# A change to a kernel

A Trainium2 kernel in raw Bass. Each change is traced through the code before it is run; then its result is given, and at the end why.

## The inputs

From the reference program:

~~~python
D_MODEL = 1024
BATCH = 1
SEQ = 1024
DEPTH = 1
D_MIX = D_MODEL
D_SGU = D_MIX // 2
SGU_GROUPS = 4
SGU_GROUP_DIM = D_SGU // SGU_GROUPS
CHUNK = 128
N_HEADS = 8
HEAD_DIM = (D_MIX - D_SGU) // N_HEADS
N_KV_HEADS = 2
GQA_GROUP = N_HEADS // N_KV_HEADS
ROT_DIM = HEAD_DIM // 4
ROPE_THETA = 500000.0
IDX_HEADS = 8
IDX_DIM = 64
TOPK_MAX = 256
Q_BLOCK = 128
D_FF = 4 * D_MODEL
EPS = 1e-6
COL_SIZES = (D_SGU, D_SGU,
             N_HEADS * HEAD_DIM,
             N_KV_HEADS * HEAD_DIM,
             N_KV_HEADS * HEAD_DIM,
             IDX_HEADS * IDX_DIM,
             IDX_DIM,
             IDX_HEADS)
D_IN = sum(COL_SIZES)
_first_inputs = first_inputs
_narrow_inputs = first_inputs
RWKV_WIDTH = D_MODEL // 2
RWKV_HEAD = 64
RWKV_HEADS = RWKV_WIDTH // RWKV_HEAD
DECAY_LORA = 64
AAA_LORA = 64
GATE_LORA = 128
LNX_EPS = 64e-5
DECAY_SCALE = math.exp(-0.5)
SSM_WIDTH = D_MODEL // 2
SSM_GROUP = 16
SSM_GROUPS = SSM_WIDTH // SSM_GROUP
SSM_STATE = 64
def setup_inputs(seed=0):
    out = dict(first_inputs(seed))
    for name, value in second_inputs(seed + 1).items():
        if name != "x":
            out[name + "_2"] = value
    return out
def setup_inputs(seed=0):
    import zlib
    import numpy as np
    out = dict(_drawn_inputs(seed))
    spreads = {}
    factors = {}
    for name, (base, spread) in spreads.items():
        noise = np.random.default_rng([zlib.crc32(name.encode()), seed]).standard_normal(out[name].shape)
        drawn = base * np.exp(spread * noise) if base else spread * noise
        out[name] = __import__('jax').numpy.asarray(drawn.astype(out[name].dtype))
    for name, factor in factors.items():
        out[name] = (out[name] * factor).astype(out[name].dtype)
    return out
~~~

## The kernel

This version passes the check below. Parts that the changes do not touch are left out, as marked.

~~~python
from contextlib import ExitStack
import numpy as np
import concourse.bass as bass
from concourse import mybir
P = 128
S = 1024
D = 1024
HALF = 512
KT = D // P
NT = S // P
D_SGU = 512
HEADS = 8
HD = 64
TOPK = 256
D_FF = 4096
FT = D_FF // P
W2 = 512
WT = W2 // P
CH = 64
SHIFT_TILES = 14
GATE_TILES = 16
SSM_TILES = 16
# ... lines 23 to 61 left out
        self.sem = ctx.enter_context(nc.semaphore(name))
        self.n = 0
class Core:
    def __init__(self, nc, ctx, dram):
        self.nc, self.ctx, self.dram = nc, ctx, dram
        self.names, self.shared = {}, {}
        self.ring_order, self.ring_turn = [], 0
        self.psum = ctx.enter_context(nc.psum_tensor("psum", [P, 8, HALF], F32))
# ... lines 70 to 73 left out
        self.silu_c = self.sbuf(ctx, "silu_c", [P, KT])
        self.setup = self.flag("setup_loaded")
        self.slab_loaded = [self.flag(f"slab_loaded_{i}") for i in range(RING)]
        self.slab_used = self.flag("slab_used")
# ... lines 78 to 97 left out
    def sbuf(self, ctx, name, shape, dt=F32):
        n = self.names[name] = self.names.get(name, 0) + 1
        return ctx.enter_context(self.nc.sbuf_tensor(name if n == 1 else f"{name}_{n}", shape, dt))
# ... lines 101 to 111 left out
    def col(self, name, t=0, n=1):
        at = COL_AT[name][0] + t
        return self.cols[:, at:at + n]
# ... lines 115 to 117 left out
class Chain:
    def __init__(self, eng, of):
        self.eng, self.of, self.n = eng, of, of.n
    def step(self, ins):
        ins.then_inc(self.of.sem, 1)
        self.n += 1
        return self.n
    def wait(self, n=None):
        self.eng.wait_ge(self.of.sem, self.n if n is None else n)
# ... lines 127 to 143 left out
    K.setup.n = 32
def split(dve, chain, x, high, low):
    sem, value = chain
    dve.tensor_copy(high, x).then_inc(sem, 1)
    dve.wait_ge(sem, value)
    return dve.tensor_tensor(out=low, in0=x, in1=high.bitcast(F32), op=ALU.subtract)
def round_tile(act, K, k, x, high):
    act.activation(high[:, k, :], x[:, k, :], ACT.Copy).then_inc(K.tile_high.sem, 1)
def rest_of_tile(dve, K, high0, k, x, high, low):
    dve.wait_ge(K.tile_high.sem, high0 + k + 1)
    dve.tensor_tensor(out=low[:, k, :], in0=x[:, k, :], in1=high[:, k, :].bitcast(F32), op=ALU.subtract) \
        .then_inc(K.tile_split.sem, 1)
# ... lines 156 to 166 left out
def dense(nc, K, weights, n_tiles, kg, kt, rhs, width, step, on="scalar", post=None, parts=None, to_split=None,
# ... lines 168 to 177 left out
    psum = K.psum
    ahead, after = K.turn_of_ring()
# ... lines 180 to 189 left out
    with ExitStack() as ctx:
# ... lines 191 to 195 left out
        def _(sp):
# ... lines 197 to 208 left out
            for to, of in side or []:
                sp.dma_start(to, of).then_inc(K.load_done.sem, 16)
# ... lines 211 to 221 left out
        def _(pe):
            def tile(i, j):
                pe.wait_ge(K.acc_free.sem, i * un + (accfree0 + j + 1))
                for g in range(kg):
# ... lines 226 to 232 left out
                    for k in range(kt):
# ... lines 234 to 237 left out
                        if parts:
                            high, low = tiles_of(parts[0]), tiles_of(parts[1])
# ... lines 240 to 307 left out
def rms_norm(nc, K, ctx, src, tiles, out, gain, bias=None, add=None, size=None, eps="eps",
             side=None, store=None):
# ... lines 310 to 390 left out
def move(nc, K, pairs):
    with nc.Block() as block:
        @block.sync
        def _(sp):
            for to, of in pairs:
                sp.dma_start(to, of).then_inc(K.load_done.sem, 16)
# ... lines 397 to 415 left out
def opening(nc, K, x, of, cos, sin, room):
    LATER = 2 * KT
    psum = K.psum
    with ExitStack() as ctx:
        silu_c = K.silu_c
# ... lines 421 to 428 left out
        _, after = K.turn_of_ring()
        at = {}
        with nc.Block() as block:
            @block.sync
            def _(sp):
                sp.dma_start(pos_i[:], K.dram["positions"].broadcast_to([P, S])).then_inc(K.load_done.sem, 16)
                for half in range(2):
                    tiles = slice(4 * half, 4 * half + 4)
                    sp.dma_start(x[:, tiles, :], of[:, tiles, :]).then_inc(landed[half].sem, 16)
# ... lines 438 to 496 left out
            def _(act):
# ... lines 498 to 500 left out
                act.activation(silu_c[:], K.col("c", 0, KT), ACT.Silu).then_inc(K.act_done.sem, 1)
# ... lines 502 to 507 left out
                act.activation(root, psum[:, 4:6, :].rearrange("p b f -> p (b f)"), ACT.Ln, scale=1.0 / D,
                               bias=K.col("eps")).then_inc(K.root_ready.sem, 1)
# ... lines 510 to 521 left out
def rotated_product(nc, K, x, parts, rot, cos, sin, room, val, w_idx):
    N = 10
    weights = K.dram["w_rot"]
    high, low = parts
    psum = K.psum
    used0, loaded0 = K.slab_used.n + RING, [f.n for f in K.slab_loaded]
    ahead, after = K.turn_of_ring()
    assert ahead
    with ExitStack() as ctx:
# ... lines 531 to 539 left out
        high0, split0, tile0, xhigh0, kept0 = K.slab_high.n, K.slab_split.n, K.tile_split.n, K.tile_high.n, K.acc_free.n + 2
# ... lines 541 to 546 left out
        with nc.Block() as block:
# ... lines 548 to 602 left out
            def _(act):
                for k in range(KT):
                    round_tile(act, K, k, x, high)
                for t in range(N):
# ... lines 607 to 609 left out
                    act.activation(rot[:, t, :], two(2 * (t % 2)), ACT.Copy).then_inc(K.acc_free.sem, 1)
# ... lines 611 to 682 left out
        psum = K.psum
# ... lines 684 to 738 left out
def select_and_gate(nc, K, parts, zu, zv, score, bits, rot, found):
    high, low = parts
    PER, TILES = 2, len(SCORED)
    ours, theirs = slice(SIGNED, TILES), slice(0, SIGNED)
    slabs = 2 * RING
    ahead, after = K.turn_of_ring()
    assert ahead
    with ExitStack() as ctx:
# ... lines 747 to 770 left out
        with nc.Block() as block:
# ... lines 772 to 781 left out
            def _(pe):
# ... lines 783 to 816 left out
                pe.wait_ge(normed, NT)
# ... lines 818 to 825 left out
            def _(act):
                def split_high(s):
# ... lines 828 to 831 left out
                    act.activation(w_high[:, s % 2, :], K.ring[:, slot, :], ACT.Copy).then_inc(slab_high, 1)
# ... lines 833 to 837 left out
                def square(n):
                    act.wait_ge(token_gelued, n + 1)
                    if n:
                        act.wait_ge(squared, n)
                    for g in range(4):
                        ins = act.activation(scrap[:, g * P:(g + 1) * P], zv[:, n, g * P:(g + 1) * P], ACT.Square,
                                             accum_out=ms[:, n, g:g + 1])
                    ins.then_inc(squared, 1)
                def gelu(n):
                    act.activation(zv[:, n, :], K.psum[:, n, :], ACT.Gelu_apprx_tanh).then_inc(token_gelued, 1)
                def scale(n):
# ... lines 849 to 851 left out
                    ins.then_inc(normed, 1)
# ... lines 853 to 863 left out
                for i in range(31):
# ... lines 865 to 886 left out
                    if i == 18:
                        act.wait_ge(squared, NT)
                        act.activation(ms[:], ms[:], ACT.Sqrt, scale=1.0 / P, bias=K.col("eps")).then_inc(root_made, 1)
# ... lines 890 to 1029 left out
def attend(nc, K, rot, val, never, found, out, gated):
# ... lines 1031 to 1037 left out
    bank_of = {step: n for n, step in enumerate(banks)}
    last_bank = [max(n for n, (of, _) in enumerate(banks) if of == i) for i in range(len(steps))]
    with ExitStack() as ctx:
# ... lines 1041 to 1045 left out
        low = K.sbuf(ctx, "minus_max", [P, 2, HEADS])
# ... lines 1047 to 1057 left out
        psum = K.psum
# ... lines 1059 to 1083 left out
        with nc.Block() as block:
# ... lines 1085 to 1173 left out
            def _(act):
# ... lines 1175 to 1183 left out
                def evict(a):
                    act.wait_ge(pv_ready, a + 1)
                    act.activation(y_t[:, a % 2, :], psum[:, VALUES + a % 2, :], ACT.Copy).then_inc(y_evicted, 1)
# ... lines 1187 to 1195 left out
                act.activation(gated_root, psum[:, VALUES:VALUES + 2, :].rearrange("p b f -> p (b f)"), ACT.Ln,
                               scale=1.0 / D_SGU, bias=K.col("eps")).then_inc(gated_rooted.sem, 1)
                act.wait_ge(gated_rooted.sem, gated_rooted.n + 1)
                act.activation(gated_root, gated_root, ACT.Exp, scale=-0.5).then_inc(gated_rooted.sem, 1)
                for i in range(len(steps) + 16):
                    if i < len(steps):
                        exponentials(i)
                    for n in copies_of(i - 2, 1):
                        to, of = turned_bank(n)
                        wait_turned(act, n)
                        act.activation(to, of, ACT.Copy).then_inc(p_copied_odd, 1)
# ... lines 1207 to 1211 left out
            def _(dve):
# ... lines 1213 to 1234 left out
                def mask(i):
# ... lines 1236 to 1242 left out
                    dve.tensor_tensor_reduce(out=logit[:, i % COPIES, 0:n], in0=keys(LOGITS + 2 * (i % 2), n),
                                             in1=never[:, score_at(b):score_at(b + 1)], scale=-HD ** -0.5,
                                             scalar=3.0e38, op0=ALU.add, op1=ALU.min,
                                             accum_out=low[:, a % 2, u:u + 1]).then_inc(logits_masked, 1)
# ... lines 1247 to 1278 left out
                for i in range(len(steps) + 18):
# ... lines 1280 to 1283 left out
                    for n in copies_of(i - 2, 0):
                        to, of = turned_bank(n)
                        wait_turned(dve, n)
                        dve.tensor_copy(to, of).then_inc(p_copied_even, 1)
# ... lines 1288 to 1300 left out
def mix_and_ffn(nc, K, x, room, hid_b, weights, x_from, w_up, w_down, gain, bias, first, x_dram, out=None):
    OUTS, PER, PAIR, MIX = 4, 2, 2 * FT, 2 * KT
    total = MIX + 2 * PAIR
    ahead, after = K.turn_of_ring()
    assert ahead
    halves = (slice(0, HALF), slice(HALF, S))
# ... lines 1307 to 1310 left out
    root_x, given = room[:, 7, :], room[:, 7, :]
    tmps = [room[:, 5, HALF:S], room[:, 5, 0:HALF]]
    psum = K.psum
    used0, loaded0 = K.slab_used.n + RING, [f.n for f in K.slab_loaded]
    ones = K.const("ones")
    if first:
        SQUARES = [("PE", KT), ("DVE", KT), ("DVE", KT), ("DVE", KT), ("DVE", OUTS), ("PE", OUTS), ("PE", KT)]
        X2_0, X2_1, O_0, X3_0, O_1, O_1E, X3_1 = range(7)
# ... lines 1319 to 1321 left out
    begin, takers, counts = [], [], {"PE": 0, "DVE": 0}
# ... lines 1323 to 1328 left out
    with ExitStack() as ctx:
# ... lines 1330 to 1357 left out
        def bank_of(half, g):
            return OUTS * (g if half == 0 else 1 - g)
# ... lines 1360 to 1365 left out
        with nc.Block() as block:
            @block.sync
            def _(sp):
                def load(n):
                    i = (n - MIX) % PAIR
                    of = weights[n % KT] if n < MIX else w_up[i] if i < FT else w_down[i - FT]
                    sp.wait_ge(w_split.sem, w_split.n + n - RING + 1)
                    sp.dma_start(K.ring[:, n % RING, :], of).then_inc(K.slab_loaded[n % RING].sem, 16)
                sp.dma_start(x[:, :, halves[0]], x_from[:, :, halves[0]]).then_inc(K.load_done.sem, 16)
                load(RING)
                sp.dma_start(x[:, :, halves[1]], x_from[:, :, halves[1]]).then_inc(residual_late.sem, 16)
                for n in range(RING + 1, MIX + PAIR + FT):
                    load(n)
                if first:
                    sp.wait_ge(added.sem, added0 + 3 * KT)
                    sp.dma_start(x_dram[:, :, halves[0]], x[:, :, halves[0]]).then_inc(stored.sem, 16)
                for n in range(MIX + PAIR + FT, total):
                    load(n)
                    if not first and n == MIX + PAIR + FT + 8:
                        for t in range(KT):
                            sp.wait_ge(scaled.sem, scaled.n + t + 1)
                            sp.dma_start(out[:, t, halves[0]], o[:, t, :]).then_inc(K.store_done.sem, 16)
                prefetch(sp, K, after, K.slab_used.n, total)
                for t in range(KT):
                    if first:
                        sp.wait_ge(added.sem, added0 + 3 * KT + t + 1)
                        sp.dma_start(x_dram[:, t, halves[1]], x[:, t, halves[1]]).then_inc(stored.sem, 16)
                    else:
                        sp.wait_ge(scaled.sem, scaled.n + KT + t + 1)
                        sp.dma_start(out[:, t, halves[1]], o[:, t, :]).then_inc(K.store_done.sem, 16)
# ... lines 1396 to 1400 left out
            def _(pe):
                def sum_of(bank, of, of_squares=None, begins=True, ends=True):
                    return pe.matmul(psum[:, bank, :], ones, of, start=begins, stop=ends)
                def mix(half, t, inside=None):
# ... lines 1405 to 1409 left out
                    for k in range(KT):
# ... lines 1411 to 1413 left out
                        high, low = source[half]
# ... lines 1415 to 1420 left out
                def sum_given(half):
                    pe.wait_ge(mix_added.sem, mix_added.n + KT * (half + 1))
                    sum_of(6 + half, given[:, halves[half]]).then_inc(summed.sem, 1)
                def sum_first_x(tiles):
                    for t in tiles:
                        pe.wait_ge(sq_made.sem, sq_made.n + begin[X2_0] + t + 1)
                        sum_of(0, o[:, t, :], begins=t == 0, ends=t == KT - 1).then_inc(sq_summed.sem, 1)
                def sum_squares(bank, group, begins=True):
                    many = SQUARES[group][1]
                    for i in range(many):
                        j = begin[group] + i
                        pe.wait_ge(sq_made.sem, sq_made.n + j + 1)
# ... lines 1433 to 1448 left out
                def down(half, q):
                    n, g, s = of_down(half, q), q // (FT // PER), q % (FT // PER)
                    pe.wait_ge(w_split.sem, w_split.n + n + 1)
                    for kk in range(PER):
                        pe.wait_ge(x_split.sem, x_split.n + half * 2 * FT + PER * q + kk + 1)
                        for t in range(OUTS):
                            at = slice((kk * OUTS + t) * P, (kk * OUTS + t + 1) * P)
                            for m, (w, h) in enumerate(((w_high, x_high), (w_high, x_low), (w_low, x_high))):
                                mm = pe.matmul(psum[:, bank_of(half, g) + t, :], w[:, n % 2, at], h[:, kk, :],
# ... lines 1458 to 1478 left out
                evicted = o_evicted if first else added
                pe.wait_ge(evicted.sem, evicted.n + OUTS)
# ... lines 1481 to 1492 left out
                pe.wait_ge(evicted.sem, evicted.n + 2 * OUTS)
# ... lines 1494 to 1496 left out
                pe.wait_ge(evicted.sem, evicted.n + 3 * OUTS)
                if first:
                    pe.wait_ge(acc_added.sem, acc_added.n + 3 * KT + OUTS)
                    sum_of(4, acc, ends=False)
                    sum_squares(4, O_1E, begins=False)
                    sum_squares(5, X3_1)
                else:
                    pe.wait_ge(acc_added.sem, acc_added.n + KT + OUTS)
# ... lines 1505 to 1507 left out
            def _(act):
                def relu(half, f):
                    wait_used(act, of_up(half, f))
                    if half:
                        act.wait_ge(x_split.sem, x_split.n + FT + f + 1)
                    bank = (4 if half == 0 else 0) + f % 2
                    act.activation(hid(f), psum[:, bank, :], ACT.Relu).then_inc(relu_done.sem, 1)
                def square(j, of):
                    if j >= 2:
                        wait_taken(act, j - 2)
                    act.activation(sq[:, j % 2, :], of, ACT.Square).then_inc(sq_made.sem, 1)
# ... lines 1519 to 1527 stand in the diff
                        act.activation(to, psum[:, bank, :], ACT.Ln, scale=1.0 / D, bias=K.col("eps")) \
                            .then_inc(log_made.sem, 1)
                    act.wait_ge(log_made.sem, log_made.n + len(logs))
                    for to, _ in pairs:
                        act.activation(to, to, ACT.Exp, scale=-0.5).then_inc(root_made.sem, 1)
                def evict(half, g):
                    wait_used(act, of_down(half, (g + 1) * (FT // PER) - 1))
                    for t in range(OUTS):
                        act.activation(o[:, g * OUTS + t, :], psum[:, bank_of(half, g) + t, :], ACT.Copy) \
                            .then_inc(o_evicted.sem, 1)
                def round_source(half, k):
                    act.activation(source[half][0][:, k, :], room[:, k, halves[half]], ACT.Copy).then_inc(pair_rounded.sem, 1)
                def round_w(n):
# ... lines 1541 to 1543 left out
                    act.activation(w_high[:, n % 2, :], K.ring[:, n % RING, :], ACT.Copy).then_inc(w_rounded.sem, 1)
                def square_output(i):
# ... lines 1546 to 1548 left out
                    if first:
                        wait_used(act, i)
                        act.activation(hid_b[:, 2 * t + half, :], mix_bank(i), ACT.Copy)
                        of = mix_bank(i)
                    else:
                        act.wait_ge(added.sem, added.n + i + 1)
                        of = x[:, t, halves[half]]
                    act.activation(msq[:, i % 2, :], of, ACT.Square).then_inc(mix_squared.sem, 1)
                def square_first_x(t):
                    act.wait_ge(added.sem, added0 + t + 1)
                    act.activation(o[:, t, :], x[:, t, halves[0]], ACT.Square).then_inc(sq_made.sem, 1)
                def round_h(k):
                    act.wait_ge(tmp_made.sem, tmp_made.n + scaled_once + k + 1)
                    if bias is None:
                        ins = act.activation(pair_high[:, k, :], tmps[k % 2], ACT.Copy)
# ... lines 1564 to 1568 left out
                for i in range(MIX):
# ... lines 1570 to 1577 left out
                    if i == KT:
                        act.wait_ge(summed.sem, summed.n + 1)
                        root(((root_o if first else root_x)[:, halves[0]], 6))
# ... lines 1581 to 1583 left out
                    if first and i == 13:
                        act.wait_ge(sq_summed.sem, sq_summed.n + KT)
                        root((root_x[:, halves[0]], 0))
# ... lines 1587 to 1597 left out
                for f in range(FT):
                    relu(0, f)
                    if f == 1:
                        act.wait_ge(summed.sem, summed.n + 2)
                        root(((root_o if first else root_x)[:, halves[1]], 7))
                    if first and 4 <= f < 4 + KT:
                        square_x(X2_1, 1, f - 4, KT + f - 4 + 1)
                    if first and f == 16:
                        act.wait_ge(summed.sem, summed.n + 3)
                        root((root_x[:, halves[1]], 7))
                if first:
                    evict(0, 0)
                    evict(0, 1)
                for f in range(FT):
# ... lines 1612 to 1618 stand in the diff
                    if first and 17 <= f < 17 + KT:
                        square_x(X3_0, 0, f - 17, 2 * KT + f - 17 + 1)
                    if first and f == 29:
                        act.wait_ge(summed.sem, summed.n + 5)
                        root((root_x[:, halves[0]], 3))
                    if not first and 6 <= f < 6 + KT:
                        square_x(Y_0, 0, f - 6, f - 6 + 1)
                    if not first and f == 18:
                        act.wait_ge(summed.sem, summed.n + 3)
                        root((root_x[:, halves[0]], 2))
                if first:
                    act.wait_ge(added.sem, added0 + 3 * KT)
# ... lines 1631 to 1650 stand in the diff
                    for t in range(OUTS):
# ... lines 1652 to 1657 stand in the diff
            def _(dve):
                def split_w(n):
                    dve.wait_ge(K.slab_loaded[n % RING].sem, loaded0[n % RING] + 16 * (n // RING + 1))
                    if n >= 2:
                        wait_used(dve, n - 2)
# ... lines 1663 to 1666 left out
                def split_hidden(half, i):
# ... lines 1668 to 1676 left out
                    dve.tensor_tensor(out=x_low[:, kk, :], in0=hid(i % FT), in1=x_high[:, kk, :].bitcast(F32),
                                      op=ALU.subtract).then_inc(x_split.sem, 1)
                def square(half, f):
                    dve.wait_ge(relu_done.sem, relu_done.n + half * FT + f + 1)
                    dve.tensor_tensor(out=hid(f), in0=hid(f), in1=hid(f), op=ALU.mult).then_inc(hid_squared.sem, 1)
                def wait_root(count):
                    dve.wait_ge(root_made.sem, root_made.n + count)
# ... lines 1684 to 1690 left out
                def add_scaled(half, t, of, column, count):
                    wait_read()
                    step(dve.scalar_tensor_tensor(out=tmp, in0=of, scalar=K.mod[:, column + t:column + t + 1],
                                                  in1=root_o[:, halves[half]], op0=ALU.mult, op1=ALU.mult))
                    dve.wait_ge(tmp_made.sem, tmp_made.n + made[0])
                    to = x[:, t, halves[half]]
                    dve.tensor_tensor(out=to, in0=to, in1=tmp, op=ALU.add).then_inc(added.sem, 1)
                    last_read[:] = [added, added0 - added.n + count + 1]
                def add_square(group, i):
                    j = begin[group] + i
                    dve.wait_ge(sq_made.sem, sq_made.n + j + 1)
# ... lines 1702 to 1706 left out
                def scale_h(half, k):
                    wait_read()
                    step(dve.scalar_tensor_tensor(out=tmp, in0=x[:, k, halves[half]], scalar=gain(k),
                                                  in1=root_x[:, halves[half]], op0=ALU.mult, op1=ALU.mult))
# ... lines 1711 to 1721 left out
                def add_output(half, g, t):
                    wait_used(dve, of_down(half, (g + 1) * (FT // PER) - 1))
                    to = x[:, g * OUTS + t, halves[half]]
# ... lines 1725 to 1736 left out
                def rest_of_source(half, k):
                    high, low = source[half]
# ... lines 1739 to 1741 left out
                def add_to_x(i):
                    half, t = i // KT, i % KT
                    if t == 0:
                        landed, of = ((K.load_done, load0), (residual_late, residual_late.n))[half]
                        dve.wait_ge(landed.sem, of + 16)
# ... lines 1747 to 1749 left out
                def add_output_square(i):
                    of, to = msq[:, i % 2, :], given[:, halves[i // KT]]
                    dve.wait_ge(mix_squared.sem, mix_squared.n + i + 1)
                    if i % KT == 0:
                        dve.tensor_copy(to, of).then_inc(mix_added.sem, 1)
                    else:
                        dve.wait_ge(mix_added.sem, mix_added.n + i)
                        dve.tensor_tensor(out=to, in0=to, in1=of, op=ALU.add).then_inc(mix_added.sem, 1)
# ... lines 1758 to 1770 left out
                def rest_of_first_h(k):
                    dve.wait_ge(pair_rounded.sem, rounded0 + k + 1)
                    high = pair_high[:, k, :].bitcast(F32)
# ... lines 1774 to 1821 left out
                for f in range(FT):
                    split_w(of_up(0, f + 1))
                    if f >= 1:
                        square(0, f - 1)
# ... lines 1826 to 1828 left out
                    if first and 3 <= f < 3 + KT:
                        add_scaled(1, f - 3, hid_b[:, 2 * (f - 3) + 1, :], 16, KT + f - 3)
# ... lines 1831 to 1834 left out
                square(0, FT - 1)
                for q in range(FT):
# ... lines 1837 to 1851 left out
                    if not first and 17 <= q < 17 + OUTS:
                        add_output(0, 0, q - 17)
                for f in range(FT):
                    split_w(of_up(1, f + 1))
                    if f >= 1:
                        square(1, f - 1)
                    if first:
                        if 3 <= f < 3 + KT:
                            add_square(O_0, f - 3)
# ... lines 1861 to 1866 left out
                    else:
                        if 1 <= f < 1 + OUTS:
# ... lines 1869 to 1877 left out
                square(1, FT - 1)
                for q in range(FT):
# ... lines 1880 to 1882 left out
                    if first and 20 <= q < 20 + OUTS:
                        add_square(O_1, q - 20)
                    if not first and 22 <= q < 22 + OUTS:
                        add_square(Y_1, q - 22)
                    if q + 1 < FT:
                        split_hidden(1, PER * (q + 1) + 1)
                    if not first and 17 <= q < 17 + OUTS:
# ... lines 1890 to 1904 stand in the diff
                    wait_root(4)
                    for t in range(KT):
                        write_out(1, t)
# ... lines 1908 to 1914 stand in the diff
                    (K.load_done, 16)):
        f.n += many
    K.slab_used.n += total
    for f in K.slab_loaded:
        f.n += 16 * (total // RING)
# ... lines 1920 to 1922 left out
R_AT = {}
_n = 0
for _name, _k in R_CONSTS:
    R_AT[_name] = (_n, _k)
    _n += _k
# ... lines 1928 to 1934 stand in the diff
    N = SHIFT_TILES + GATE_TILES
    psum = K.psum
    used0, loaded0 = K.slab_used.n + RING, [f.n for f in K.slab_loaded]
    high0, split0, tile0, xhigh0 = K.slab_high.n, K.slab_split.n, K.tile_split.n, K.tile_high.n
    free0, mixed0, load0 = K.acc_free.n + 2, K.posted.n + 2, K.load_done.n
    pe_sem, act_sem, dve_sem = K.pe_done.sem, K.act_done.sem, K.dve_done.sem
    pe0, act0, dve0 = K.pe_done.n, K.act_done.n, K.dve_done.n
    ahead, after = K.turn_of_ring()
# ... lines 1943 to 1946 left out
    for j in range(WT):
        PE_EVENTS += [("rates", j, 0), ("rates", j, 1), ("sums", j, 0), ("sums", j, 1), ("bonus", j, 0), ("bonus", j, 1)]
        ACT_EVENTS += [("rate", j, 0), ("a", j, 0), ("rate", j, 1), ("a", j, 1), ("square", j, 0), ("square", j, 1)]
# ... lines 1950 to 1961 left out
    with ExitStack() as ctx:
# ... lines 1963 to 1974 left out
        M, B = SSM_TILES, BLOCK
        dt, are, small, em, theta, turns, cos, sin, half, t0, t1, nr, ar, ai, rden, cr, ci = (
            buf(n, (P, M)) for n in (
                "dt", "are", "dt_are", "expm1", "theta", "theta_turns", "cos_theta", "sin_theta", "sin_half", "s5_t0",
                "s5_t1", "nr", "abar_re", "abar_im", "rden", "coef_re", "coef_im"))
# ... lines 1980 to 1983 left out
        a_im = K.col("a_im", 0, M)
# ... lines 1985 to 1999 left out
        win_dram, table_dram, q_dram, lag_dram = s5_dram
# ... lines 2001 to 2030 left out
        with nc.Block() as block:
            @block.vector
            def _(dve):
# ... lines 2034 to 2062 left out
                    done(("before", j, g), dve.tensor_tensor(out=tmp[:, g, :], in0=run[:, g, :], in1=rate[:, g, :],
                                                             op=ALU.subtract))
# ... lines 2065 to 2223 left out
                def add_skip(g):
                    dve.wait_ge(stage_copied.sem, stage_copied.n + 8 + 4 * (g + 1))
                    first = turned_stage[0:16].rearrange("p n (s f) -> p (n s) f", f=P)[:, :, 0:16]
                    dve.tensor_tensor(out=first, in0=first, in1=skip_at[:, g], op=ALU.add).then_inc(skip_added.sem, 1)
                done("one_less", dve.tensor_scalar(one_less[:], K.col("mu", 0, SHIFT_TILES), -1.0, 1.0, op0=ALU.mult,
# ... lines 2229 to 2235 stand in the diff
                    if n + 2 < N:
                        split_w(n + 2)
                    j, i = steps_of(n)
                    if i == 1:
# ... lines 2240 to 2279 left out
            def _(sp):
# ... lines 2281 to 2289 left out
                def store_part(j, g, c, of, signal):
                    sp.dma_start(parts_dram[4 * g:4 * g + 4, :, c, j, :].rearrange("n p t -> p n t"),
                                 of.rearrange("p (n t) -> p n t", t=P)).then_inc(signal.sem, 16)
# ... lines 2293 to 2331 left out
                for n in range(N):
# ... lines 2333 to 2344 left out
                    if n >= SHIFT_TILES:
                        t = n - SHIFT_TILES
                        sp.wait_ge(K.acc_free.sem, free0 + n + 1)
                        sp.dma_start(gate_dram[t], stage(t)).then_inc(gates_stored[t % 2].sem, 16)
# ... lines 2349 to 2371 left out
            def _(pe):
# ... lines 2373 to 2399 left out
                def sums(j, g):
                    pe.wait_ge(act_sem, act_at["square", j, g])
# ... lines 2402 to 2452 left out
            def _(act):
# ... lines 2454 to 2476 left out
                def copy_gate(j, g):
                    act.wait_ge(pe_sem, pe_at["gate", j, g])
                    done(("gate", j, g), act.activation(gate[:, j, at(g)], psum[:, 4 + (2 * j + g) % 4, :], ACT.Copy))
                def drain(j, g):
# ... lines 2481 to 2483 left out
                    done(("rate", j, g), act.activation(rate[:, g, :], psum[:, 4, :], ACT.Sigmoid, bias=K.col("w0", j)))
                    done(("a", j, g), act.activation(a[:, g, :], psum[:, 5, :], ACT.Sigmoid, bias=K.col("a0", j)))
                def square(j, g):
                    act.wait_ge(dve_sem, dve_at["kk", j, g])
                    if j:
                        act.wait_ge(early[g].sem, early0[g] + EARLY * j)
                    done(("square", j, g), act.activation(norm[:, g, :], kk[:, g, :], ACT.Square))
                def exps(j, g):
                    act.wait_ge(dve_sem, dve_at["before", j, g])
# ... lines 2493 to 2501 left out
                def invert(j):
                    for g in range(2):
                        act.wait_ge(dve_sem, dve_at["guard", j, g])
                        done(("log", j, g), act.activation(norm[:, g, :], norm[:, g, :], ACT.Ln))
                    for g in range(2):
                        act.wait_ge(act_sem, act_at["log", j, g])
                        done(("inverse", j, g), act.activation(norm[:, g, :], norm[:, g, :], ACT.Exp, scale=-0.5))
                def left(j, g):
# ... lines 2510 to 2516 stand in the diff
                        done(name, act.activation(x[:], x[:], ACT.Sin))
                    done("exp_small", act.activation(t0[:], small[:], ACT.Exp))
                def copy_stage(turn, ready, rows):
                    act.wait_ge(ready[0].sem, ready[0].n + ready[1])
                    if turn:
                        act.wait_ge(stage_stored.sem, stage_stored.n + 16 * turn)
                    for four in range(4):
                        act.activation(turned_stage[rows, four, :], psum[rows, 4 + four, :], ACT.Copy) \
                            .then_inc(stage_copied.sem, 1)
                act.wait_ge(dve_sem, dve_at["one_less"])
                for n in range(N):
                    keep(n)
                    if n == 16:
                        done("dt", act.activation(dt[:], K.col("log_dt", 0, M), ACT.Exp))
# ... lines 2531 to 2551 left out
                    if n >= 3 and j < WT:
                        if i == 0:
                            drain(j, 0)
                        if i == 1:
                            drain(j, 1)
                            square(j, 0)
                            square(j, 1)
# ... lines 2559 to 2572 left out
def rwkv_chunks(nc, K, parts_dram, con, decay, y, bonus, gate, room, more_room, u_tokens, u_dram):
    H, LEVELS = HEADS, 4
    with ExitStack() as ctx:
# ... lines 2576 to 2595 left out
        parts = room.rearrange("p a s -> p (a s)")[:, 0:2 * N_PARTS * W2] \
# ... lines 2597 to 2600 left out
        low = buf("a_low", (P, H, CH))
# ... lines 2602 to 2621 left out
        psum = K.psum
# ... lines 2623 to 2629 left out
        def bank_heads(bank, n=HD):
# ... lines 2631 to 2635 left out
        with nc.Block() as block:
            @block.sync
            def _(sp):
                sp.dma_start(parts[:, 0, 0:BETA_END], parts_dram[0, :, 0:BETA_END]).then_inc(loaded_even, 16)
                sp.dma_start(parts[:, 0, BETA_END:], parts_dram[0, :, BETA_END:]).then_inc(first_ends.sem, 16)
                for n in range(1, NT):
                    if n >= 2:
                        sp.wait_ge(rho_made, n - 1)
                    sp.dma_start(parts[:, n % 2], parts_dram[n]).then_inc(loaded[n % 2], 16)
# ... lines 2645 to 2898 left out
            def _(act):
                def copy_turned(n, m):
                    of = psum[:, 4 + m, :]
# ... lines 2902 to 2908 left out
                def copy_right_v(n):
                    act.wait_ge(bv_ready, n + 1)
                    act.activation(right[:, :, 1, :], bank_heads(4), ACT.Copy).then_inc(bv_copied, 1)
                def copy_w(n, lv):
                    act.wait_ge(w_ready, LEVELS * n + lv + 1)
                    act.activation(flat(W), psum[:, 0, :], ACT.Copy).then_inc(w_copied, 1)
                def copy_x(n, k):
                    x, ready, done, bank = ((x0, x0_ready, x0_copied, 0), (x1, x1_ready, x1_copied, 2))[k]
                    for q in range(2):
                        act.wait_ge(ready, 2 * n + q + 1)
                        act.activation(x[:, 4 * q:4 * q + 4].rearrange("p h a d -> p (h a d)"), psum[:, bank + q, :],
                                       ACT.Copy).then_inc(done, 1)
# ... lines 2921 to 2924 left out
                def copy_inside(n):
                    for c in range(2):
                        act.wait_ge(inside_ready, 2 * n + c + 1)
                        act.activation(y[:, :, n * P + c * CH:n * P + (c + 1) * CH],
                                       bank_heads((7, 4)[c])[:, 0:WT, :], ACT.Copy).then_inc(inside_copied, 1)
                def square(n):
                    act.wait_ge(centred, n + 1)
                    if n:
                        act.wait_ge(var_ready, n)
                    act.activation(sq[:].rearrange("p (j t) -> p j t", j=WT), y[:, :, tokens(n)], ACT.Square) \
                        .then_inc(squared, 1)
                def copy_variance(n):
                    act.wait_ge(var_ready, n + 1)
                    if n:
                        act.wait_ge(normed, n)
# ... lines 2940 to 2973 left out
            def _(dve):
# ... lines 2975 to 3041 left out
                def norm(n):
# ... lines 3043 to 3055 left out
                    dve.tensor_tensor(out=at, in0=at, in1=gate[:, :, tokens(n)], op=ALU.mult).then_inc(normed, 1)
# ... lines 3057 to 3098 left out
            def _(pool):
# ... lines 3100 to 3122 left out
                def shift_bonus(n):
                    if n:
                        pool.wait_ge(normed, n)
# ... lines 3126 to 3142 left out
def u2_tokens(nc, K, parts, room, con, decay, decay_dram):
    high, low = parts
    used0, loaded0 = K.slab_used.n, [f.n for f in K.slab_loaded]
    ahead, after = K.turn_of_ring()
# ... lines 3147 to 3210 left out
def rwkv_output(nc, K, out, y, parts, g_a, gate_dram, s5, s5_dram, u_dram):
# ... lines 3212 to 3215 left out
    high, low = parts
    psum = K.psum
    used0, loaded0 = K.slab_used.n + RING, [f.n for f in K.slab_loaded]
    high0, split0, tile0, xhigh0 = K.slab_high.n, K.slab_split.n, K.tile_split.n, K.tile_high.n
    free0, gated0, load0, pool0 = K.acc_free.n + 2, K.posted.n + 2, K.load_done.n, K.pool_done.n
    ahead, after = K.turn_of_ring()
    assert ahead
    LOADS = 4 + 2 * B
    with ExitStack() as ctx:
# ... lines 3225 to 3232 left out
        with nc.Block() as block:
            @block.sync
            def _(sp):
                for half in range(2):
                    tiles = slice(4 * half, 4 * half + 4)
                    sp.dma_start(g_a[:, tiles, :], gate_dram[tiles].rearrange("t p s -> p t s")).then_inc(landed[half].sem, 16)
# ... lines 3239 to 3305 left out
def ssm_blocks(nc, K, s5, u, y):
    mag, table, q, win_t, toeplitz = s5
    N, B, QUADS = SSM_TILES, BLOCK, SSM_TILES // 4
    psum = K.psum
    with ExitStack() as ctx:
# ... lines 3311 to 3322 left out
        with nc.Block() as block:
# ... lines 3324 to 3362 left out
            def _(pe):
# ... lines 3364 to 3402 left out
                def turn_y(four):
                    pe.wait_ge(out_copied, 2 * four + 2)
                    for half in range(2):
                        if four:
                            pe.wait_ge(y_made, 2 * (four - 1) + half + 1)
                        for i in range(4):
                            of = y_tok[:, four % 2, 4 * half + i].rearrange("p s g c -> p (s g c)")
# ... lines 3410 to 3425 left out
            def _(act):
# ... lines 3427 to 3431 left out
                def copy_out(four):
# ... lines 3433 to 3435 left out
                    for g in range(2):
                        act.activation(y_tok[:, four % 2, :, :, g, :].rearrange("p m s c -> p s m c"),
                                       psum[:, 4 + g, :].rearrange("p (s m c) -> p s m c", s=4, m=B), ACT.Copy) \
# ... lines 3439 to 3451 left out
def combine(nc, K, ya, yb, ys, gate, gate_dram):
    dram = K.dram
    with ExitStack() as ctx:
# ... lines 3455 to 3458 left out
        parts = K.pair(ctx, "ys", [P, WT, S])
# ... lines 3460 to 3468 left out
        dense(nc, K, dram["w_glu"][0:KT], KT, 1, WT, None, S,
              lambda eng, acc, t, j: eng.activation(yb[:, bass.ds(t, 1), :], acc, ACT.Identity, bias=bias(t, 0)),
              parts=parts, to_split=ys, side=[(gate[:], gate_dram)])
        dense(nc, K, dram["w_glu"][KT:2 * KT], KT, 1, WT, None, S,
              lambda eng, acc, t, j: eng.activation(stage[:, j], acc, ACT.Sigmoid, bias=bias(t, 1)), post=mix,
              parts=parts)
def build(nc, dram):
    with ExitStack() as ctx:
        K = Core(nc, ctx, dram)
        full, narrow = KT * P, WT * P
        K.ring_order = [
            (dram["w_ada"], full), (dram["w_rot"], full), (dram["w_v"], full),
            (dram["w_out"], full), ([dram["w_shift"][t] for t in SHIFT_ORDER], full), (dram["w_u2"], full),
            (dram["w_rwkv_proj"], narrow), (dram["w_glu"][0:KT], narrow), (dram["w_glu"][KT:2 * KT], narrow),
            (dram["w_out2"], full),
        ]
        load_setup(nc, K)
        x_t = dram["x"].rearrange("(t p) s -> p t s", p=P)
        merged = K.sbuf(ctx, "merged", [P, KT, S])
        with ExitStack() as proj:
# ... lines 3489 to 3494 left out
            zu = merged[:, 0:4, :]
            zv = merged[:, 4:8, :].rearrange("p t (a f) -> p (t a) f", f=D_SGU)
            with ExitStack() as inner:
                parts = K.pair(inner, "h", [P, KT, S])
                with ExitStack() as angles:
                    cos = K.sbuf(angles, "cos", [P, S])
                    sin = K.sbuf(angles, "sin", [P, S])
                    opening(nc, K, merged, x_t, cos, sin, rot)
                    rotated_product(nc, K, merged, parts, rot, cos, sin, score, val, w_idx)
                index_scores(nc, K, rot, w_idx, score, bits)
# ... lines 3505 to 3510 stand in the diff
            mix_and_ffn(nc, K, x2, merged, o, dram["w_out"], x_t, dram["w_ff1"], dram["w_ff2"], lambda t: K.mod[:, 32 + t:33 + t],
                      lambda t: K.mod[:, 24 + t:25 + t], True, x3, lambda t: K.col("norm1_g", t))
        parts_dram = nc.dram_tensor("rwkv_parts", (NT, P, N_PARTS, WT, P), F32).ap()
        decay_dram = nc.dram_tensor("rwkv_decay", (HD, HEADS, S // CH), F32).ap()
        u_dram = nc.dram_tensor("ssm_inputs", (P, BLOCK * W2), F32).ap()
        gate_dram = nc.dram_tensor("ssm_gate_dram", (GATE_TILES, P, S), F32).ap()
# ... lines 3517 to 3527 stand in the diff
            u2_tokens(nc, K, parts, u_tokens, con, decay, decay_dram)
        with ExitStack() as sm:
            y = K.sbuf(sm, "y", [P, WT, S])
            with ExitStack() as rw:
                M = SSM_TILES
# ... lines 3533 to 3537 left out
                s5 = (mag[:], table, q, win_t, toeplitz)
                room = s5_room[:, 0:KT * S].rearrange("p (t s) -> p t s", t=KT)
                rwkv_chunks(nc, K, parts_dram, con, decay, y, bonus, gate, room, s5_room[:, KT * S:KT * S + 8 * HALF],
                            u_tokens[:].rearrange("p t s -> p (t s)"), u_dram)
                with ExitStack() as inner:
                    g_a = K.sbuf(inner, "g_a", [P, KT, S])
                    rwkv_output(nc, K, merged, y, K.pair(inner, "y", [P, WT, S]), g_a, gate_dram, s5, s5_dram, u_dram)
# ... lines 3545 to 3547 left out
            combine(nc, K, merged, yb, y, g_b, gate_dram[KT:2 * KT].rearrange("t p s -> p t s"))
        with ExitStack() as last:
            x4 = K.sbuf(last, "x4", [P, KT, S])
            hidden = K.sbuf(last, "hidden_upper", [P, FT // 2, HALF])
            mix_and_ffn(nc, K, x4, merged, hidden, dram["w_out2"], x3, dram["w_ff_up"], dram["w_ff_down"],
                      lambda t: K.col("norm2_g", t), None, False, None, dram["out"].rearrange("(t p) s -> p t s", p=P))
# ... lines 3554 to 3668 left out
~~~

## The check

Each version is built for the chip and then run in the instruction-level simulator with its race detector on. The run must end, and the outputs must be finite and agree with the reference within bounds. A version can fail by a data race, a semaphore race, a deadlock, NaN or inf, wrong values, a read of memory that it has not written, or a refusal by the build. The simulator fills memory that was never written with NaN and refuses most reads of bytes that still belong to an earlier tile.

## Change 1, to the kernel above

~~~diff
--- before.py
+++ after.py
@@ -1519,9 +1519,11 @@
                 def square_x(group, half, t, count, first_tile=0):
                     act.wait_ge(added.sem, added0 + count)
                     square(begin[group] + t - first_tile, x[:, t, halves[half]])
-                def square_o(group, i, t):
-                    square(begin[group] + i, o[:, t, :])
+                def square_o(group, i, of):
+                    square(begin[group] + i, of)
                 logs = []
+                def load_log_table(n):
+                    act.activation(K.silu_c[:, n:n + 1], K.col("eps"), ACT.Ln)
                 def root(*pairs):
                     for to, bank in pairs:
                         logs.append(to)
@@ -1612,7 +1614,7 @@
                     relu(1, f)
                     if first and f < KT:
                         act.wait_ge(o_evicted.sem, o_evicted.n + f + 1)
-                        square_o(O_0, f, f)
+                        square_o(O_0, f, o[:, f, :])
                     if first and f == 12:
                         act.wait_ge(summed.sem, summed.n + 4)
                         root((root_o[:, halves[0]], 2))
@@ -1631,20 +1633,16 @@
                     evict(1, 0)
                     for t in range(OUTS):
                         act.wait_ge(o_evicted.sem, o_evicted.n + 2 * OUTS + t + 1)
-                        square_o(O_1, t, t)
+                        square_o(O_1, t, o[:, t, :])
                     wait_used(act, of_down(1, FT - 1))
                     for t in range(OUTS):
-                        if t % 2 == 0:
-                            act.activation(o[:, OUTS + t, :], psum[:, bank_of(1, 1) + t, :], ACT.Copy) \
-                                .then_inc(o_evicted.sem, 1)
-                            act.wait_ge(o_evicted.sem, o_evicted.n + 3 * OUTS + t // 2 + 1)
-                        else:
-                            act.wait_ge(o_evicted_dve.sem, o_evicted_dve.n + t // 2 + 1)
-                        square_o(O_1E, t, OUTS + t)
+                        square_o(O_1E, t, psum[:, bank_of(1, 1) + t, :])
+                    load_log_table(0)
                     act.wait_ge(sq_summed.sem, sq_summed.n + KT + OUTS)
                     root((root_o[:, halves[1]], 4))
                     for t in range(KT):
                         square_x(X3_1, 1, t, 3 * KT + t + 1)
+                    load_log_table(1)
                     act.wait_ge(sq_summed.sem, sq_summed.n + 2 * KT + OUTS)
                     root((root_x[:, halves[1]], 5))
                 else:
@@ -1652,6 +1650,7 @@
                         square_x(Y_1, 1, t, KT + t + 1)
                     for t in range(OUTS):
                         square_x(Y_1E, 1, OUTS + t, KT + OUTS + t + 1, OUTS)
+                    load_log_table(2)
                     act.wait_ge(sq_summed.sem, sq_summed.n + OUTS)
                     root((root_x[:, halves[1]], 4))
             @block.vector
@@ -1890,15 +1889,22 @@
                         add_output(1, 0, q - 17)
                 if first:
                     wait_used(dve, of_down(1, FT - 1))
-                    for t in (1, 3):
+                    for t in range(OUTS):
                         dve.tensor_copy(o[:, OUTS + t, :], psum[:, bank_of(1, 1) + t, :]).then_inc(o_evicted_dve.sem, 1)
+                    def normed(half, t):
+                        dve.scalar_tensor_tensor(out=hid_b[:, 2 * t + half, :], in0=x[:, t, halves[half]], scalar=out(t),
+                                                 in1=root_x[:, halves[half]], op0=ALU.mult, op1=ALU.mult)
+                    dve.wait_ge(x_split.sem, x_split.n + 2 * PAIR)
+                    wait_root(6)
+                    for t in range(KT):
+                        normed(0, t)
+                    dve.wait_ge(o_evicted_dve.sem, o_evicted_dve.n + OUTS)
                     wait_root(7)
                     for t in range(KT):
                         add_scaled(1, t, o[:, t, :], 40, 3 * KT + t)
                     wait_root(8)
                     for t in range(KT):
-                        dve.scalar_tensor_tensor(out=room[:, t, :], in0=x[:, t, :], scalar=out(t), in1=root_x,
-                                                 op0=ALU.mult, op1=ALU.mult)
+                        normed(1, t)
                 else:
                     for t in range(OUTS):
                         add_output(1, 1, t)
@@ -1908,7 +1914,7 @@
     for f, many in ((w_rounded, total), (w_split, total), (x_rounded, 2 * PAIR), (x_split, 2 * PAIR), (pair_rounded, MIX + 2 * KT),
                     (pair_split, MIX + 2 * KT), (relu_done, 2 * FT), (hid_squared, 2 * FT), (first_half_used, 2 * FT),
                     (sq_made, len(takers)), (acc_added, counts["DVE"]), (sq_summed, counts["PE"]), (tmp_made, made[0]),
-                    (o_evicted, 3 * OUTS + 2 if first else 0), (o_evicted_dve, 2 if first else 0),
+                    (o_evicted, 3 * OUTS if first else 0), (o_evicted_dve, OUTS if first else 0),
                     (summed, 5 if first else 3), (root_made, 8 if first else 4), (log_made, 8 if first else 4),
                     (added, 4 * KT if first else MIX + 2 * KT), (stored, 16 * (1 + KT) if first else 0),
                     (scaled, 0 if first else 2 * KT), (mix_squared, MIX), (mix_added, MIX), (residual_late, 16),
@@ -1928,7 +1934,7 @@
 N_R = _n
 ALPHA, RHO, BETA, KAPPA, BETA_END, KAPPA_END, V_PART, N_PARTS = 0, 1, 2, 3, 4, 5, 6, 7
 SHIFT_ORDER = (13, 12) + tuple(first + j for j in range(WT) for first in (0, 4, 8))
-def shift_and_features(nc, K, h, parts, parts_dram, decay_dram, gate_dram, mag, s5_dram):
+def shift_and_features(nc, K, normed, h, parts, parts_dram, decay_dram, gate_dram, mag, s5_dram):
     dram = K.dram
     high, low = parts
     gate, bonus = h[:, 0:WT, :], h[:, WT:2 * WT, :]
@@ -2229,7 +2235,7 @@
                                                    op1=ALU.add))
                 split_w(0)
                 for k in range(KT):
-                    rest_of_tile(dve, K, xhigh0, k, h, high, low)
+                    rest_of_tile(dve, K, xhigh0, k, normed, high, low)
                 split_w(1)
                 dve.wait_ge(K.load_done.sem, load0 + 32)
                 for n in range(N):
@@ -2510,7 +2516,7 @@
                     act.wait_ge(dve_sem, dve_at["left", j, g])
                     done(("left", j, g), act.activation(e1[:, g, :], run[:, g, :], ACT.Exp, scale=-DECAY_SCALE))
                 for k in range(KT):
-                    round_tile(act, K, k, h, high)
+                    round_tile(act, K, k, normed, high)
                 def angles():
                     act.wait_ge(dve_sem, made["angles"])
                     for name, x in (("sin", sin), ("cos", cos), ("half", half)):
@@ -3505,6 +3511,7 @@
                 select_and_gate(nc, K, parts, zu, zv, score, bits, rot, found)
             attend(nc, K, rot, val, score, found, merged[:, 4:8, :], merged[:, 0:4, :])
         x3 = nc.dram_tensor("x3", (P, KT, S), F32).ap()
+        mag = K.sbuf(ctx, "magnitude", [P, SSM_TILES])
         with ExitStack() as mid:
             x2 = K.sbuf(mid, "x2", [P, KT, S])
             o = K.sbuf(mid, "o", [P, FT // 2, HALF])
@@ -3517,11 +3524,10 @@
         s5_dram = [nc.dram_tensor(name, shape, F32).ap() for name, shape in (
             ("s5_win", (P, 2, 4, HALF)), ("s5_table", (P, 2, SSM_TILES, P)), ("s5_q", (P, 2, SSM_TILES, PW, 16)),
             ("s5_lag", (16, 2, 4, HALF)))]
-        mag = K.sbuf(ctx, "magnitude", [P, SSM_TILES])
         gate, bonus = merged[:, 0:WT, :], merged[:, WT:2 * WT, :]
         with ExitStack() as split_h:
             parts = K.pair(split_h, "h", [P, KT, S])
-            shift_and_features(nc, K, merged, parts, parts_dram, decay_dram, gate_dram, mag, s5_dram)
+            shift_and_features(nc, K, o[:].rearrange("p (t a) f -> p t (a f)", a=2), merged, parts, parts_dram, decay_dram, gate_dram, mag, s5_dram)
             u_tokens = K.sbuf(split_h, "u_by_token", [P, WT, S])
             con = K.sbuf(split_h, "chunk_consts", [P, 17, CH])
             decay = K.sbuf(split_h, "decay", [P, WT, S // CH])
~~~

### Trace

1. Hunks in order.
- `square_o(group, i, of)` takes an operand. `load_log_table(n)` writes `K.silu_c[:, n:n+1]` as Ln of eps, on ScalarE.
- O_0 call: `o[:, f, :]` is passed, so the operand is unchanged.
- End of half 1: O_1 is unchanged. O_1E now squares `psum[:, bank_of(1, 1) + t, :]`; the even-tile copy to `o` and the waits on `o_evicted` and `o_evicted_dve` go away. Two table loads precede the roots.
- Else branch: `load_log_table(2)`.
- DVE tail: four copies instead of tiles 1 and 3; `normed(half, t)` writes `hid_b`; new waits on `x_split`, root 6 and `o_evicted_dve`.
- Totals: `o_evicted` 12 instead of 14, `o_evicted_dve` 4 instead of 2.
- `shift_and_features` takes `normed`; `rest_of_tile` and `round_tile` read it.
- `mag` is allocated before `mid`. The call passes a view of `o` after `mid` has closed.

2. Semaphore totals. `evict(0,0)`, `evict(0,1)` and `evict(1,0)` make 3 × 4 = 12 increments of `o_evicted`. The DVE loop makes 4 of `o_evicted_dve`. PE's largest printed wait is `evicted.n + 3 * OUTS` = 12, and it covers banks 4..7 from `evict(1, 0)`. The O_1 waits reach 2*4+3+1 = 12. Both totals agree with the new tuple.

3. Root counts. On ACT: 1 and 2 in the mix loop, 3 at f=1, 4 at f=16, 5 at f=12 of half 1, 6 at f=29 (`root_x`, half 0), 7 (`root_o`, half 1), 8 (`root_x`, half 1). `wait_root(6)` before `normed(0, t)` is therefore the right root. X3_0's squares waited on `added0 + 2*KT + f - 17 + 1`, up to 3*KT, and root 6 follows their sum, so half 0 of `x` has landed too. Root 8 does the same for half 1.

4. Does `normed` overwrite hidden values still being read? The last down step has PER*q+kk+1 = 2*31+1+1 = 64, plus 2*FT = 64, giving 128. `2 * PAIR` is 4 * 32 = 128. The subtraction that reads `hid(i % FT)` signals `x_split`, so `x_split.n + 2 * PAIR` closes DVE's read. It also reads `x_high`, the rounded tile, so rounding comes before it (the wait is on a left-out line). PE reads only `x_high` and `x_low`. That overwrite is ordered.

5. Does `o` inside this function arrive complete? `add_scaled(1, t, o[:, t, :], ...)` for t=0..3 reads ACT's `evict(1, 0)`. ACT waited for those counts in O_1 before root 7, and `wait_root(7)` carries that. For t=4..7 the data is DVE's own copies, and `o_evicted_dve.n + OUTS` covers the read after write, which the Trainium skill's Vector engine page says the DRAIN alone does not make safe. As for overwriting `o[4..7]`, ACT's O_0 squares read those tiles at f=4..7, and DVE consumed that group in `add_square(O_0, ...)` after `sq_made`. Closed.

6. Table loads. `K.silu_c` is [P, 8]; columns 0, 1 and 2 are in range, a [P,1] input and output are legal on ScalarE, and Ln(1e-6) is finite. Its printed producer is in `opening`, blocks earlier. No later printed line reads it as silu.

7. The removed waits and the new PSUM read. `bank_of(1, 1)` = 4 * (1 - 1) = 0, so the banks are 0, 1, 2, 3. ACT runs `wait_used(act, of_down(1, FT - 1))`, then `square_o(O_1E, t, psum[:, t, :])` for t=0..3. DVE runs `wait_used(dve, of_down(1, FT - 1))`, then `dve.tensor_copy(o[:, OUTS + t, :], psum[:, t, :])` for t=0..3. Both are released by the same last PE step.
- First trip: ACT reads bank 0 over all partitions, and DVE reads bank 0 over all partitions. Does any wait order them? ACT's removed waits were the only ones on `o_evicted_dve` here. `square` waits on `wait_taken(act, j - 2)`; for t=0 and t=1, j-2 is an O_1 item consumed by DVE, earlier than the copies, which says nothing about the copies. For t=2 and t=3 the takers are PE, still nothing about DVE's copies.
- In the other direction, DVE's copies wait on nothing from ACT between `wait_used` and the copy.
- Before, ACT read banks 0 and 2, DVE read banks 1 and 3, and ACT took the odd tiles from `o` after a wait. No bank was shared.

8. Are two reads of one bank harmless? By bytes they commute. The Trainium skill's PSUM page says the opposite for banks: two different engines on one bank and quadrant at once raise `PSUM_COLLISION`, ScalarE-read with VectorE-read included, and colliding reads mostly return wrong data. All four quadrants are shared here. No line forces disjoint times.

9. The view of `o` after `mid` closes. With `mag` ahead, `x2` is 8*1024*4 = 32768 bytes at A and `o` is 16*512*4 = 32768 bytes at A+32768. On a stack allocator, a pair of two such tensors puts high on `x2` and low on `o`, if high is allocated first (the body of `pair` is left out). Then `low[:, k]` = `normed[:, k]` − `high[:, k]` is exactly in place, and `tile_high` orders ACT's read before that write. The view `(t a) f -> t (a f)` sends `hid_b[:, 2t+half]` to tile t, half `half`, matching the writer. Bytes are read under the name that wrote them. Moving `mag` 64 bytes is what makes this line up; it holds on that allocation order, a small residual risk.

10. `h` now serves only `gate` and `bonus` on the printed lines. Other reads inside `shift_and_features` are left out.

11. Weighing. Counts, roots and reuse of `hid_b` and `o` hold. The uncovered access is step 7: ScalarE and VectorE both read banks 0..3 after one shared release, with nothing between them. The memory rule calls that a collision, and it is met before the aliasing of step 9. The doubt is whether the detector counts read against read. The forecast is a PSUM bank conflict.

Verdict before the run: it fails with a data race (chance of passing: 45 in 100).

### Result

The version failed with a data race.

~~~text
PsumBankConflict: PSUM bank conflict (core 0): Activation READ(psum) and the earlier DVE READ(psum) both use PSUM bank 0, partitions 0-31, and nothing orders them: the earlier instruction is DVE instruction #1570 and engine Activation is only synchronized with DVE instructions through #1569.
Prior Instruction I-11611 : DVE TensorCopy wait:S[slab_used]>=182 out=[dt.float32@merged_set+2048:[[8192, 128], [1, 512]]] in=[dt.float32@psum_set:[[4096, 128], [1, 512]]]  update:S[ffn_o_evicted_dve]++1
Current Instruction I-9767 : ACT Activation wait:S[ffn_square_added]>=27 out=[dt.float32@merged_set+4096:[[8192, 128], [1, 512]]] in=[dt.float32@psum_set:[[4096, 128], [1, 512]], 0, 1, 0] func=ActivationFunctionType.Square  update:S[ffn_square_made]++1
~~~

## Trying a fix

Step 7 found this. The Activation READ is the `O_1E` square at t=0; DVE #1570, updating `ffn_o_evicted_dve`, is the copy into `o[:, OUTS, :]`. Both read bank 0. ACT's wait for 27 covers only an O_1 item. ACT needs that copy's count, tile by tile.

~~~diff
--- before.py
+++ after.py
@@ -1637,4 +1637,5 @@
                     wait_used(act, of_down(1, FT - 1))
                     for t in range(OUTS):
+                        act.wait_ge(o_evicted_dve.sem, o_evicted_dve.n + t + 1)
                         square_o(O_1E, t, psum[:, bank_of(1, 1) + t, :])
                     load_log_table(0)
~~~

Each ACT square of bank t now follows DVE's copy of bank t, while DVE may go on to another bank. The copies need only the last down step and O_1 squares that ACT issues earlier, so no cycle forms, and no total changes. The remaining risk is what the first fault hid: the closed `o` read through `normed`, whose overlap with the pair rests on allocation order in left-out lines, and reads inside `shift_and_features` that are not printed. Chance of passing: 85 in 100.

The patched version passed the check.

The run bears out the cause and the forecast, in the simulator; the patched version was not run on a chip. The patch cures the fault and keeps all of the change. It gives up ScalarE squaring a bank before VectorE has copied it. Holding each copy behind its square's `sq_made` count would also order the reads. "covers only an O_1 item" is too narrow: the count takes in all 27 first DVE-taken squares, ending with O_1's third.

## Why change 1 failed

The Trainium skill's PSUM page gives the rule: two engines on one bank and quadrant at once raise `PSUM_COLLISION`, two reads included, and colliding reads mostly return wrong data. The first kernel kept the engines on different banks and squared the odd tiles from `o` after an `o_evicted_dve` wait. The result on a chip would depend on whether the two reads overlap in time; the failing version was not run on one.

The trace in hindsight. Step 7 decided it, and its claim that t=0 waits on an O_1 item holds. The message settles the doubt that step 11 stated: the checker does count a read against a read. Step 9 rested on a guess at the allocation order inside `pair`; the failing run stopped before showing it, but the patched version keeps that view of `o` and passes in the simulator. Step 4's rounding order and step 10's other reads of `h` rested on left-out lines.

To carry over. When a change makes ScalarE read a PSUM bank directly that VectorE also copies out, check that a semaphore orders the two reads wherever they touch the same bank and quadrant, or keep the engines on different banks or quadrants; a shared release from the producing matmul does not order them, and two reads can collide.
